# A change to a kernel

A Trainium2 kernel in Tile. Each change is traced through the code before it is run; then its result is given, and at the end why.

## The inputs

From the reference program:

~~~python
D_MODEL = 1024
BATCH = 1
SEQ = 1024
DEPTH = 1
RET_HEADS = 4
RET_DK = 128
RET_DV = 128
RET_CHUNK = 128
RET_FWD_DECAY_OFFSET = 5.0
RET_BWD_DECAY_OFFSET = 5.5
RET_THETA_BASE = 10000.0
DIFF_HEADS = 4
DIFF_DH = 64
DIFF_DV = 2 * DIFF_DH
Q_BLOCK = 128
N_BUCKETS = 32
MAX_DISTANCE = 128
N_EXPERTS = 16
EXPERT_FF = 1024
CAPACITY_FACTOR = 2
NORM_EPS = 1e-6
RET_QK_W = RET_HEADS * RET_DK
RET_V_W = RET_HEADS * RET_DV
DIFF_QK_W = DIFF_HEADS * DIFF_DH
DIFF_V_W = DIFF_HEADS * DIFF_DV
N_BRANCHES = 2
IN_SIZES = (RET_QK_W, RET_QK_W, RET_V_W, RET_V_W,
            DIFF_QK_W, DIFF_QK_W, DIFF_QK_W, DIFF_QK_W, DIFF_V_W,
            D_MODEL, D_MODEL)
IN_COLS = sum(IN_SIZES)
kernel_name = 'hybrid_retention_diffattn_ec_moe'
_drawn_inputs = setup_inputs
def setup_inputs(seed: int = 0) -> dict:
    key = jax.random.key(seed)
    ks = jax.random.split(key, 24)
    f32 = jnp.float32
    nrm = lambda k, shape, s: jax.random.normal(k, shape, f32) * s
    gain = lambda k, shape: 1.0 + 0.02 * jax.random.normal(k, shape, f32)
    L, D = DEPTH, D_MODEL
    return {
        'x': nrm(ks[0], (BATCH, SEQ, D), 1.0),
        'c': nrm(ks[1], (BATCH, D), 1.0),
        'w_ada': nrm(ks[2], (L, D, 6 * D), D ** -0.5),
        'b_ada': nrm(ks[3], (L, 6 * D), 0.01),
        'norm_mix_g': gain(ks[4], (L, D)),
        'w_in': nrm(ks[5], (L, D, IN_COLS), D ** -0.5),
        'ret_gn_g': gain(ks[6], (L, RET_V_W)),
        'diff_subln_g': gain(ks[7], (L, DIFF_DV)),
        'lambda_q1': nrm(ks[8], (L, DIFF_DH), 0.1),
        'lambda_k1': nrm(ks[9], (L, DIFF_DH), 0.1),
        'lambda_q2': nrm(ks[10], (L, DIFF_DH), 0.1),
        'lambda_k2': nrm(ks[11], (L, DIFF_DH), 0.1),
        'w_ret_out': nrm(ks[12], (L, RET_V_W, D), RET_V_W ** -0.5),
        'w_diff_out': nrm(ks[13], (L, DIFF_V_W, D), DIFF_V_W ** -0.5),
        'w_o': nrm(ks[14], (L, D, D), D ** -0.5),
        'rel_bias': nrm(ks[15], (N_BUCKETS, DIFF_HEADS), 0.5),
        'norm_ffn_g': gain(ks[16], (L, D)),
        'w_router': nrm(ks[17], (L, D, N_EXPERTS), D ** -0.5),
        'w_exp_gate': nrm(ks[18], (L, N_EXPERTS, D, EXPERT_FF), D ** -0.5),
        'w_exp_up': nrm(ks[19], (L, N_EXPERTS, D, EXPERT_FF), D ** -0.5),
        'w_exp_down': nrm(ks[20], (L, N_EXPERTS, EXPERT_FF, D), EXPERT_FF ** -0.5),
        'final_g': gain(ks[21], (D,)),
    }
def setup_inputs(seed=0):
    import zlib
    import numpy as np
    out = dict(_drawn_inputs(seed))
    spreads = {}
    factors = {'b_ada': 3.06,
     'norm_mix_g': 3.633,
     'ret_gn_g': 4.72,
     'diff_subln_g': 6.559,
     'lambda_q1': 3.116,
     'lambda_k1': 8.0,
     'lambda_q2': 8.0,
     'norm_ffn_g': 3.662,
     'final_g': 2.749}
    for name, (base, spread) in spreads.items():
        noise = np.random.default_rng([zlib.crc32(name.encode()), seed]).standard_normal(out[name].shape)
        drawn = base * np.exp(spread * noise) if base else spread * noise
        out[name] = __import__('jax').numpy.asarray(drawn.astype(out[name].dtype))
    for name, factor in factors.items():
        out[name] = (out[name] * factor).astype(out[name].dtype)
    return out
~~~

## The kernel

This version passes the check below. Parts that the changes do not touch are left out, as marked.

~~~python
import math
from contextlib import ExitStack
import numpy as np
import concourse.bass as bass
import concourse.tile as tile
from concourse import mybir
from concourse._compat import with_exitstack
F32 = mybir.dt.float32
F32R = mybir.dt.float32r
BF = mybir.dt.bfloat16
I32 = mybir.dt.int32
AF = mybir.ActivationFunctionType
OP = mybir.AluOpType
AX = mybir.AxisListType
PSUM = bass.MemoryType.PSUM
# ... lines 16 to 18 left out
NT = 8
# ... lines 20 to 33 left out
def shape_constants():
# ... lines 35 to 55 left out
    oh = np.zeros((32, 2048), _f)
    oh[bucket, np.arange(2047)] = 1.0
# ... lines 58 to 60 left out
    return {"k_tab": t, "k_dec": dec.reshape(128, 512), "k_cs": cs, "k_oh": oh, "k_cand": cand.reshape(128, 1120), "k_id": np.eye(128, dtype=_f)}
def lay_out(w):
    w_in = np.asarray(w["w_in"])[0]
    rq, rk, rv, rg, q1, q2, k1, k2, dv, gr, gd = np.split(
# ... lines 65 to 75 left out
    win = np.concatenate([blocks(pair(q1, q2)), blocks(pair(k1, k2)), wide(dv),
# ... lines 77 to 80 left out
    def col(v, n=8):
        return np.asarray(v).reshape(n, 128).T
    cols = np.concatenate([col(w["c"]), col(w["norm_mix_g"]), col(np.asarray(w["b_ada"])[0, 0:1024]),
# ... lines 84 to 87 left out
    return {
        "x": np.asarray(w["x"])[0], "w_ada": np.asarray(w["w_ada"])[0], "w_in": win, "w_out": wout,
        "w_o": np.asarray(w["w_o"])[0], "cols": cols, "lam": lam, "rows": rows,
        "gn": np.asarray(w["ret_gn_g"]), "rel_bias": np.asarray(w["rel_bias"]),
# ... lines 92 to 96 left out
def encoder_block(ctx: ExitStack, tc: tile.TileContext, a, out, lim=99, tap=None):
    nc = tc.nc
    V, A, G, T, SY = nc.vector, nc.scalar, nc.gpsimd, nc.tensor, nc.sync
    ctx.enter_context(tc.manual_schedule())
    def r32(ap):
        return ap.bitcast(F32)
    def mm(o, l, r, start, stop):
        T.matmul(o, l, r, start=start, stop=stop)
    def mm3(o, lh, ll, rh, rl, start, stop):
        mm(o, lh, rh, start, False)
        mm(o, lh, rl, False, False)
        mm(o, ll, rh, False, stop)
    def split(hi, lo, src):
        A.activation(hi, src, AF.Copy)
        V.tensor_tensor(lo, src, r32(hi), op=OP.subtract)
    def bcast_rows(ap, n=128):
        return bass.AP(tensor=ap.tensor, offset=ap.offset, ap=[[0, n]] + [list(d) for d in ap.ap[1:]])
    def rsqrt(pool, v, n, tg):
# ... lines 115 to 118 left out
        V.tensor_scalar(i[:], i[:], -1.0, float(0x5F3759DF), op0=OP.mult, op1=OP.add)
# ... lines 120 to 122 left out
        for s in range(3):
# ... lines 124 to 128 left out
            V.scalar_tensor_tensor(y[:], t[:], 1.5, r, op0=OP.add, op1=OP.mult)
            r = y[:]
        return y
    def rms(pool, q, tg):
        v = pool.tile([128, 1], F32, name=tg + "_v", bufs=2)
        V.tensor_scalar(v[:], q, 1.0 / D, EPS, op0=OP.mult, op1=OP.add)
        y = pool.tile([128, 1], F32, name=tg + "_y", bufs=2)
        A.activation(y[:], v[:], AF.Sqrt)
        m = pool.tile([128, 1], F32, name=tg + "_m", bufs=2)
        V.tensor_scalar(m[:], v[:], -0.5, None, op0=OP.mult)
        V.reciprocal(y[:], y[:])
        V.scalar_tensor_tensor(m[:], y[:], m[:], y[:], op0=OP.mult, op1=OP.mult)
        V.scalar_tensor_tensor(y[:], m[:], 1.5, y[:], op0=OP.add, op1=OP.mult)
        return y
    clock = [0]
    later = []
    def defer(n, f):
        later.append((clock[0] + n, f))
# ... lines 147 to 155 left out
    cp = ctx.enter_context(tc.tile_pool(name="cp", bufs=1))
    dp = ctx.enter_context(tc.tile_pool(name="dp", bufs=1, space=DRAM))
# ... lines 158 to 172 left out
    class Weights:
# ... lines 174 to 176 left out
        def ring(self, pool, tag, n):
            self.rings.append((pool, tag, n, []))
        def load(self):
            while self.loads < len(src):
                for pool, tag, n, q in self.rings:
                    if len(q) < n:
                        break
                    if q[0] < self.splits:
                        q.pop(0)
# ... lines 186 to 188 left out
                q.append(self.loads)
# ... lines 190 to 193 left out
        def split_to(self, n):
            while self.splits < min(n, self.loads):
                i = self.splits
                h = ws.tile([128, 1024], F32R, name="hi", bufs=HL)
                l = ws.tile([128, 1024], F32R, name="lo", bufs=HL)
                split(h[:], l[:], self.raw.pop(i)[:])
# ... lines 200 to 204 left out
        def take(self, n=1):
            self.held = self.taken
            self.split_to(self.held + HL)
            r = [self.hl.pop(self.taken + i) for i in range(n)]
            self.taken += n
            return r
    W = Weights()
    W.ring(ws, "raw", 2)
    cols = cp.tile([128, 33], F32, name="cols")
    SY.dma_start(cols[:], a["cols"])
    idt = cp.tile([128, 128], F32, name="idt")
    SY.dma_start(idt[:], a["k_id"])
    ident = idt[:]
    tab = cp.tile([128, C_N], F32, name="tab")
    aff = cp.tile([128, 8, 16], F32, name="aff")
    ones = cp.tile([128, 128], F32, name="ones")
    V.memset(ones[:], 1.0)
# ... lines 222 to 225 left out
    us = dp.tile([4, 2048], F32, name="us")
# ... lines 227 to 237 left out
    hctx = ctx.enter_context(ExitStack())
    hp = hctx.enter_context(tc.tile_pool(name="hp", bufs=1))
    hH = hp.tile([128, 8, 1024], F32R, name="hH")
    hL = hp.tile([128, 8, 1024], F32R, name="hL")
    pctx = ctx.enter_context(ExitStack())
    pp = pctx.enter_context(tc.tile_pool(name="pp", bufs=2, space=PSUM))
    RIGHT = "right"
    sctx = ctx.enter_context(ExitStack())
    sp = sctx.enter_context(tc.tile_pool(name="sp", bufs=1, side=RIGHT))
    sc = cp.tile([128, 8], F32, name="sc")
    A.activation(sc[:], cols[:, 0:8], AF.Silu)
    b1p = cp.tile([128, 8], F32, name="b1p")
    V.tensor_scalar(b1p[:], cols[:, 24:32], 1.0, None, op0=OP.add)
    wa = {}
    def load_wa(j):
        w = sp.tile([128, 8, 2, 128], F32, name="wada", bufs=3)
        for m in range(2):
            SY.dma_start(w[:, :, m, :], a["w_ada"][:, m * 1024 + j * 128:m * 1024 + (j + 1) * 128]
                         .rearrange("(k p) c -> p k c", p=128))
        wa[j] = w
    xT = sp.tile([128, 8, 1024], F32, name="xT")
# ... lines 259 to 270 stand in the diff
        for u in range(2):
            p = pp.tile([128, 4, 128], F32, name="t")
            for k in range(4):
                T.transpose(p[:, k, :], x[:, (u * 4 + k) * 128:(u * 4 + k + 1) * 128], ident)
            o = xT[:, u * 4:u * 4 + 4, t * 128:(t + 1) * 128]
            if u:
# ... lines 277 to 346 stand in the diff
    done = []
    def finish():
        while done:
            done.pop(0)()
    def proj_T(evac):
        (hi, lo), = W.take()
        for half in range(2):
            s = slice(half * 512, half * 512 + 512)
            p = pp.tile([128, 512], F32, name="mm")
            for g in range(4):
                if g == 0:
                    finish()
                for k in range(g * 2, g * 2 + 2):
                    c = slice(k * 128, k * 128 + 128)
                    mm3(p[:], hi[:, c], lo[:, c], hH[:, k, s], hL[:, k, s], k == 0, k == 7)
                if g == 3:
                    done.append(lambda p=p, half=half: evac(p, half))
                yield
    def proj_N(evac):
        hl2 = W.take(2)
        for t2 in range(4):
            p = pp.tile([128, 2, 256], F32, name="mm")
            for u in range(2):
                s = slice((t2 * 2 + u) * 128, (t2 * 2 + u) * 128 + 128)
                for g in range(2):
                    if u == 0 and g == 0:
                        finish()
                    for k in range(g * 4, g * 4 + 4):
                        hi, lo = hl2[g]
                        c = slice((k % 4) * 256, (k % 4) * 256 + 256)
                        mm3(p[:, u, :], hH[:, k, s], hL[:, k, s], hi[:, c], lo[:, c], k == 0, k == 7)
                    if u and g:
                        done.append(lambda p=p, t2=t2: evac(p, t2))
                    yield
    def evac_qk(i):
        f = 0.125 if i < 4 else 1.0
        dst = qs if i < 4 else ks
        def go(p, half):
            oh_ = evp.tile([128, 512], F32R, name="ev0")
            ol_ = evp.tile([128, 512], F32R, name="ev1")
            A.activation(oh_[:], p[:], AF.Copy, scale=f)
            V.scalar_tensor_tensor(ol_[:], p[:], f, r32(oh_[:]), op0=OP.mult, op1=OP.subtract)
            s = slice(half * 512, half * 512 + 512)
            def st():
                SY.dma_start(r32(dst[i % 4, 0, :, s]), r32(oh_[:]))
                SY.dma_start(r32(dst[i % 4, 1, :, s]), r32(ol_[:]))
            defer(2, st)
        return go
    def evac_v(c):
        def go(p, t2):
            oh_ = evp.tile([128, 2, 256], F32R, name="ev0")
            ol_ = evp.tile([128, 2, 256], F32R, name="ev1")
            split(oh_[:], ol_[:], p[:])
            def st():
                for l, o in ((0, oh_), (1, ol_)):
                    SY.dma_start(r32(vs[l, t2 * 256:(t2 + 1) * 256, c * 256:(c + 1) * 256])
                                 .rearrange("(t p) c -> p t c", p=128), r32(o[:]))
            defer(2, st)
        return go
    tiles = {}
    def evac_r(n, c):
        def go(p, t2):
            o = evp.tile([128, 2, 256], F32, name="ev0")
            if n in "vg":
                A.activation(o[:], p[:], AF.Copy)
            else:
                f = KSCALE if n == "k" else 1.0
                t1 = evp.tile([128, 2, 2, 2, 64], F32, name="ev1")
                for u in range(2):
                    t = t2 * 2 + u
                    px = p[:, u, :].rearrange("p (h d) -> p h d", h=4)
                    cb = tiles["cst"][:, t, None, 0:64].to_broadcast([128, 4, 64])
                    sb = tiles["cst"][:, t, None, 64:128].to_broadcast([128, 4, 64])
                    V.scalar_tensor_tensor(o[:, u, :].rearrange("p (h d) -> p h d", h=4), px, f, cb,
                                           op0=OP.mult, op1=OP.mult)
                    V.scalar_tensor_tensor(t1[:, u].rearrange("p h f d -> p (h f) d"), px, f, sb,
# ... lines 423 to 430 stand in the diff
    def gen_d():
        for i in range(3):
            for half in range(2):
                evac_qk(i)(pa[i][half], half)
                tick()
        for i in range(3, 8):
            yield from proj_T(evac_qk(i))
        for c in range(2):
            yield from proj_N(evac_v(c))
        for c in range(2):
            yield from proj_N(evac_r("v", c))
# ... lines 442 to 463 stand in the diff
        ls = sp.tile([128, 2], F32, name="ls")
        lj = sp.tile([128, 64], F32, name="lj")
        nlam = cp.tile([128, 1], F32, name="nlam")
        tiles["nlam"] = nlam
        def load_w(m, k2):
            w = sp.tile([128, 2, 1024], F32, name="wada", bufs=3)
            SY.dma_start(w[:], a["w_ada"][k2 * 256:(k2 + 1) * 256, (m + 2) * 1024:(m + 3) * 1024]
                         .rearrange("(k p) c -> p k c", p=128))
            return w
        order = [(m, k2) for m in range(4) for k2 in range(4)]
        wq = [load_w(*o) for o in order[:2]]
        yield
        for u in range(2):
            V.scalar_tensor_tensor(lj[:], lt[:, 2 * u], 1.0, lt[:, 2 * u + 1], op0=OP.mult, op1=OP.mult,
                                   accum_out=ls[:, u:u + 1])
        A.activation(ls[:], ls[:], AF.Exp)
        V.tensor_tensor(nlam[:], ls[:, 1:2], ls[:, 0:1], op=OP.subtract)
        V.tensor_scalar(nlam[:], nlam[:], -LAM_INIT, None, op0=OP.add)
        for m in range(4):
            ac = sp.tile([128, 1024], F32, name="ac2", bufs=2)
            br = sp.tile([1, 1024], F32, name="br")
            SY.dma_start(br[:], a["rows"][m:m + 1, :])
            for k2 in range(4):
                w = wq.pop(0)
                n = m * 4 + k2 + 2
                if n < 16:
                    wq.append(load_w(*order[n]))
                for u in range(2):
                    k = k2 * 2 + u
                    if k == 0:
                        V.tensor_scalar(ac[:], w[:, 0], sc[:, 0:1], None, op0=OP.mult)
                    else:
                        V.scalar_tensor_tensor(ac[:], w[:, u], sc[:, k:k + 1], ac[:], op0=OP.mult, op1=OP.add)
                yield
            yield
            for u in range(2):
                p = pp.tile([128, 512], F32, name="t")
                mm(p[0:1, :], ones[:, 0:1], ac[:, u * 512:(u + 1) * 512], True, True)
                V.tensor_tensor(br[:, u * 512:(u + 1) * 512], p[0:1, :], br[:, u * 512:(u + 1) * 512], op=OP.add)
            yield
            SY.dma_start(modrow[m:m + 1, :], br[:])
    def weave(main, side, nm, ns):
        i = j = 0
        for _ in main:
            i += 1
            tick()
            while j < ns and j * nm < i * ns:
                j += 1
                tick()
                if next(side, side) is side:
                    j = ns
        for _ in side:
# ... lines 516 to 522 stand in the diff
    nlam = tiles["nlam"]
    if lim < 2:
        return
    actx = ctx.enter_context(ExitStack())
    ap_ = actx.enter_context(tc.tile_pool(name="ap", bufs=1, side=RIGHT))
    cst = tiles["cst"] = ap_.tile([128, 8, 128], F32, name="cst")
    def gen_attn():
        hd, qd = {}, {}
        def load_h(h):
            strip = ap_.tile([128, 1920], F32, name="strip", bufs=1)
            SY.dma_start(strip[:], bass.AP(tensor=bs.tensor, offset=bs.offset + h * 128 * 2047 + 127,
                                           ap=[[2046, 128], [1, 1920]]))
            kk = []
            for s in range(2):
                kt = ap_.tile([128, 1024], F32R, name="kt", bufs=3)
                SY.dma_start(r32(kt[:]), r32(bass.AP(tensor=ks.tensor,
                             offset=ks.offset + h * 262144 + s * 65536, ap=[[131072, 2], [1024, 64], [1, 1024]])))
                kk.append(kt)
            hd[h] = (strip, kk)
        def load_v(h):
            vh = ap_.tile([128, 8, 128], F32R, name="vh")
            vl = ap_.tile([128, 8, 128], F32R, name="vl")
            for l, v in ((0, vh), (1, vl)):
                SY.dma_start(r32(v[:]), r32(vs[l, :, h * 128:(h + 1) * 128]).rearrange("(t p) c -> p t c", p=128))
            hd[h] += (vh, vl)
        def load_q(h, q2):
            qq = []
            for l in range(2):
                q = ap_.tile([128, 2, 256], F32R, name="qt%d" % l, bufs=2)
                for s in range(2):
                    SY.dma_start(r32(q[:, s]), r32(bass.AP(
                        tensor=qs.tensor, offset=qs.offset + h * 262144 + l * 131072 + s * 65536 + q2 * 256,
                        ap=[[0, 2], [1024, 64], [1, 256]])))
                qq.append(q)
            qd[h, q2] = qq
        load_h(0)
        load_q(0, 0)
        load_v(0)
        SY.dma_start(cst[:], a["k_cs"])
        def scores(i):
            h, q2, b = i
            qb = q2 * 2 + b
            strip, kk = hd[h][:2]
            qq = qd[h, q2]
            ps = []
            for s in range(2):
                p = pp.tile([128, 1024], F32, name="big")
                for f in range(2):
                    for l in range(2):
                        mm(p[:, f * 512:(f + 1) * 512], qq[l][:, s, b * 128:(b + 1) * 128],
# ... lines 573 to 617 stand in the diff
            p = pp.tile([128, 512], F32, name="t")
            for k in range(8):
                ah, al = at[h, q2][k // 4]
                mm3(p[:, 0:256], vh[:, k], vl[:, k], ah[:, k % 4], al[:, k % 4], k == 0, k == 7)
            y = ap_.tile([128, 256], F32, name="y")
            A.activation(y[:], p[:, 0:256], AF.Copy)
            defer(2, lambda: SY.dma_start(yds[h, :, q2 * 256:(q2 + 1) * 256], y[:]))
        its = [(h, q2, b) for h in range(4) for q2 in range(4) for b in range(2)]
# ... lines 626 to 631 stand in the diff
                if b == 1 and n + 1 < 32:
# ... lines 633 to 653 stand in the diff
                yield from proj_N(evac_r(n, c))
    weave(gen_r(), gen_attn(), 96, 99)
    finish()
    flush()
    actx.close()
    if lim < 3:
        return
    rctx = ctx.enter_context(ExitStack())
    rp = rctx.enter_context(tc.tile_pool(name="rp", bufs=1, side=RIGHT))
    def gen_ret():
        gsub = rp.tile([128, 1], F32, name="gsub")
        V.tensor_scalar(gsub[:], cols[:, 32:33], 1.0 - LAM_INIT, None, op0=OP.mult)
        dec = rp.tile([128, 512], F32, name="dec")
        gnb = rp.tile([128, 512], F32, name="gnb")
        st = [rp.tile([128, 4, 2, 128], F32, name="st%d" % n) for n in range(8)]
        sf = rp.tile([128, 4, 128], F32, name="sf")
        ys = [(h, slice(f * 512, f * 512 + 512)) for h in range(4) for f in range(2)]
        def load_y(u):
            h, c = ys[u]
            y = rp.tile([128, 512], F32, name="lq", bufs=2)
            SY.dma_start(y[:], yds[h, :, c])
# ... lines 675 to 678 left out
        for u in range(8):
# ... lines 680 to 682 left out
            A.activation(y[:], y[:], AF.Square)
            yield
            p = pp.tile([128, 512], F32, name="t")
            mm(p[0:1, :], ones[:, 0:1], y[:], True, True)
            sr = rp.tile([1, 512], F32, name="lg", bufs=2)
            A.activation(sr[:], p[0:1, :], AF.Copy)
            defer(2, lambda u=u, sr=sr: SY.dma_start(ssd[0:1, u * 512:(u + 1) * 512], sr[:]))
            yield
        def norm_scale():
# ... lines 692 to 695 left out
            V.tensor_scalar(sm_[:], sm_[:], 1.0 / 128, EPS, op0=OP.mult, op1=OP.add)
# ... lines 697 to 734 left out
        for n in range(7, -1, -1):
# ... lines 736 to 739 left out
            for f, cc in ((0, C_KDF), (1, C_KDB)):
                G.tensor_tensor(vd[:, :, f, :], v3, tab[:, cc:cc + 4, None].to_broadcast([128, 4, 128]), op=OP.mult)
            kh = rp.tile([128, 512], F32R, name="kh")
            kl = rp.tile([128, 512], F32R, name="kl")
            split(kh[:], kl[:], o["k"][:])
# ... lines 745 to 750 left out
            split(vh[:], vl[:], vd[:].rearrange("p h f e -> p h (f e)"))
            next(side, None)
            yield
            p = pp.tile([128, 4, 2, 128], F32, name="big")
            for h in range(4):
                c = slice(h * 128, h * 128 + 128)
                mm3(p[:, h].rearrange("p f e -> p (f e)"), kh[:, c], kl[:, c], vh[:, h], vl[:, h], True, True)
            next(side, None)
            yield
            A.activation(st[n][:, :, 0, :], p[:, :, 0, :], AF.Copy)
            if n:
                for h in range(4):
                    V.scalar_tensor_tensor(st[n - 1][:, h, 1, :], st[n][:, h, 1, :], GB128[h], p[:, h, 1, :],
                                           op0=OP.mult, op1=OP.add)
        for _ in side:
            yield
        def last(n, y):
            p = pp.tile([128, 4, 128], F32, name="t")
            for h in range(4):
                T.transpose(p[:, h, :], y[:, h, :], ident)
            yo = rp.tile([128, 4, 128], F32, name="yo")
            A.activation(yo[:], p[:], AF.Copy)
            defer(2, lambda: SY.dma_start(yrs[:, :, n * 128:(n + 1) * 128].rearrange("h e c -> e h c"), yo[:]))
        prev = None
        for n in range(8):
# ... lines 776 to 778 left out
            for x in "kq":
                p = pp.tile([128, 4, 128], F32, name="t")
                for h in range(4):
                    T.transpose(p[:, h, :], o[x][:, h * 128:(h + 1) * 128], ident)
                th[x] = rp.tile([128, 4, 128], F32R, name="th" + x)
                tl[x] = rp.tile([128, 4, 128], F32R, name="tl" + x)
                split(th[x][:], tl[x][:], p[:])
# ... lines 786 to 788 left out
            for f, sr in ((0, sf[:]), (1, st[n][:, :, 1, :])):
                split(sth[:, :, f * 128:f * 128 + 128], stl[:, :, f * 128:f * 128 + 128], sr)
            yield
            p = pp.tile([128, 4, 128], F32, name="t")
            for h in range(4):
                mm3(p[:, h, :], th["k"][:, h], tl["k"][:, h], th["q"][:, h], tl["q"][:, h], True, True)
            sm = rp.tile([128, 512], F32, name="vd")
            V.tensor_tensor(sm[:], p[:].rearrange("p h c -> p (h c)"), dec[:], op=OP.mult)
            if n < 7:
                for h in range(4):
                    V.scalar_tensor_tensor(sf[:, h, :], sf[:, h, :], GF128[h], st[n][:, h, 0, :],
                                           op0=OP.mult, op1=OP.add)
# ... lines 801 to 803 left out
            split(sh[:], sl[:], sm[:])
            vh = rp.tile([128, 512], F32R, name="kh")
            vl = rp.tile([128, 512], F32R, name="kl")
            split(vh[:], vl[:], o["v"][:])
# ... lines 808 to 810 left out
            pc = pp.tile([128, 4, 2, 128], F32, name="big")
            for h in range(4):
                mm3(pc[:, h].rearrange("p f e -> p (f e)"), th["q"][:, h], tl["q"][:, h], sth[:, h], stl[:, h],
                    True, True)
            sg = rp.tile([128, 512], F32, name="sg")
            A.activation(sg[:], o["g"][:], AF.Sigmoid)
            G.tensor_tensor(sg[:], sg[:], o["g"][:], op=OP.mult)
            G.tensor_tensor(sg[:], sg[:], gnb[:], op=OP.mult)
            yield
            pi = pp.tile([128, 4, 128], F32, name="t")
            for h in range(4):
                c = slice(h * 128, h * 128 + 128)
                mm3(pi[:, h, :], sh[:, c], sl[:, c], vh[:, c], vl[:, c], True, True)
            y = rp.tile([128, 4, 128], F32, name="y", bufs=2)
            A.activation(y[:], pi[:], AF.Copy)
            yield
            for f, cc in ((0, C_QDF), (1, C_QDB)):
                for h in range(4):
                    V.scalar_tensor_tensor(y[:, h, :], pc[:, h, f, :], tab[:, cc + h:cc + h + 1], y[:, h, :],
                                           op0=OP.mult, op1=OP.add)
# ... lines 831 to 839 left out
            V.tensor_scalar(ve[:], mv[:, :, 1], EPS, None, op0=OP.add)
            r = rsqrt(rp, ve[:], 4, "gr")
            yield
            for h in range(4):
                V.tensor_scalar(y[:, h, :], y[:, h, :], mv[:, h, 0:1], r[:, h:h + 1], op0=OP.subtract, op1=OP.mult)
            G.tensor_tensor(y[:], y[:], sg[:].rearrange("p (h e) -> p h e", h=4), op=OP.mult)
# ... lines 846 to 850 left out
    def evac_g(i):
        def go(p, half):
            o = evp.tile([128, 512], F32, name="ev0")
            A.activation(o[:], p[:], AF.Sigmoid)
            defer(2, lambda: SY.dma_start(gts[i, :, half * 512:half * 512 + 512], o[:]))
# ... lines 856 to 859 left out
    def load_br(half):
        s = slice(half * 512, half * 512 + 512)
        for nm, sr in (("r", yrs), ("d", ydn)):
# ... lines 863 to 865 left out
            for u in range(2):
                raw = op1.tile([128, 2, 512], F32, name="yraw", bufs=2)
                SY.dma_start(raw[:], sr[u * 2:u * 2 + 2, :, s].rearrange("h e c -> e h c"))
                raws.append(raw)
            yield
            yield
            for u in range(2):
                split(hh[:, u * 2:u * 2 + 2], ll[:, u * 2:u * 2 + 2], raws[u][:])
# ... lines 874 to 892 left out
    weave(gen_g(), gen_side(), 126, 145)
# ... lines 894 to 906 left out
    W.ahead()
    e1 = ctx.enter_context(tc.tile_pool(name="e1", bufs=1))
    pp = ctx.enter_context(tc.tile_pool(name="pq", bufs=1, space=PSUM))
# ... lines 910 to 914 left out
    def rows_in():
# ... lines 916 to 918 left out
        gf = op2.tile([128, 1024], F32, name="xr", bufs=2)
# ... lines 920 to 922 left out
    def out_tile(t, ps, quick):
        E2 = V if quick else G
        rows = slice(t * 128, (t + 1) * 128)
        xr = op2.tile([128, 1024], F32, name="xr", bufs=2)
        SY.dma_start(xr[:], a["x"][rows, :])
        x1 = op2.tile([128, 1024], F32, name="x1", bufs=2)
        V.tensor_tensor(x1[:], ps[:], ga1[:], op=OP.mult)
        yield 1
        E2.tensor_tensor(x1[:], x1[:], xr[:], op=OP.add)
        yield 0 if quick else 2
        sq = op2.tile([128, 1], F32, name="sq", bufs=2)
        A.activation(xr[:], x1[:], AF.Square, accum_out=sq[:])
        SY.dma_start(acc[rows, :], x1[:])
        yield 1
        V.tensor_scalar(sq[:], sq[:], 1.0 / D, EPS, op0=OP.mult, op1=OP.add)
# ... lines 938 to 941 left out
        E2.tensor_tensor(h2[:], h2[:], B2[:], op=OP.add)
# ... lines 943 to 945 left out
        for w in range(2):
            p = pp.tile([128, 4, 128], F32, name="t", bufs=2)
            for k in range(4):
                T.transpose(p[:, k, :], h2[:, (w * 4 + k) * 128:(w * 4 + k + 1) * 128], ident)
            A.activation(h2T[:, w * 4:w * 4 + 4, :], p[:], AF.Copy)
        yield 1
        p = pp.tile([128, 512], F32, name="t", bufs=2)
        for k in range(8):
            mm(p[:, 0:16], h2T[:, k, :], wrt[:, k, :], k == 0, k == 7)
# ... lines 955 to 960 left out
        A.activation(ex[:], p[:, 0:16], AF.Exp, bias=mx[:], accum_out=z[:])
# ... lines 962 to 964 left out
    def step_tails():
        for e in list(tails):
# ... lines 967 to 969 left out
            while True:
                n = next(e[0], None)
                if n is None:
# ... lines 973 to 979 left out
    for half in range(2):
        mh = op1.tile([128, 8, 512], F32R, name="mh")
        ml = op1.tile([128, 8, 512], F32R, name="ml")
        def merge(j, p):
            g = gq.pop((half, j))
            V.tensor_tensor(g[:], p[:], g[:], op=OP.mult)
            G.tensor_tensor(g[:, 0], g[:, 0], g[:, 1], op=OP.add)
            return g
        def merge2(j, g):
            split(mh[:, j], ml[:, j], g[:, 0])
        m1, m2 = [], []
        for j in range(8):
            (hi, lo), = W.take()
            p = pp.tile([128, 2, 512], F32, name="big", bufs=3)
            if j < 7:
                load_gates(half, j + 1)
            for u, nm in enumerate("rd"):
                for k in range(4):
                    c = slice((u * 4 + k) * 128, (u * 4 + k + 1) * 128)
                    mm3(p[:, u], hi[:, c], lo[:, c], br[nm][0][:, k], br[nm][1][:, k], k == 0, k == 3)
                if u == 0 and m1:
                    jj, pp_ = m1.pop()
                    m2.append((jj, merge(jj, pp_)))
                elif u and m2:
                    merge2(*m2.pop())
                step_tails()
                if j == 0 and u == 0:
                    W.load()
            m1.append((j, p))
            if half == 0 and j == 2:
                gf = rows_in()
            if half == 0 and j == 4:
                V.scalar_tensor_tensor(A2[:], A2[:], 1.0, gf[:], op0=OP.add, op1=OP.mult)
                W.ring(e1, "eraw", 10)
                W.load()
        jj, pp_ = m1.pop()
# ... lines 1016 to 1019 left out
        for tg in range(2):
            ps = [pp.tile([128, 1024], F32, name="big", bufs=3) for u in range(2)]
            for k in range(8):
                (hi, lo), = W.take()
                for u in range(2):
                    c = slice((tg * 2 + u) * 128, (tg * 2 + u) * 128 + 128)
                    for f in range(2):
                        w = slice(f * 512, f * 512 + 512)
                        mm3(ps[u][:, w], mh[:, k, c], ml[:, k, c], hi[:, w], lo[:, w], k == 0, k == 7)
# ... lines 1029 to 1031 left out
            for u in range(2):
                t = half * 4 + tg * 2 + u
                tails.append([out_tile(t, ps[u], t >= 6), u])
# ... lines 1035 to 1045 left out
    ep = ctx.enter_context(tc.tile_pool(name="ep", bufs=1, side=RIGHT))
    W.ring(ep, "eraw2", 11)
    W.load()
    W.ahead()
# ... lines 1050 to 1057 left out
    V.tensor_copy(onb[:], ones[:])
    for it in range(10):
# ... lines 1060 to 1064 left out
        p = pp.tile([128, 512], F32, name="t", bufs=2)
        for g in range(8):
            mm(p[:, 0:112], onb[:], cm[:, g].rearrange("p j e -> p (j e)"), g == 0, g == 7)
# ... lines 1068 to 1071 left out
        V.tensor_reduce(ji[:], cn[:].rearrange("p j e -> p e j"), axis=AX.X, op=OP.add)
# ... lines 1073 to 1083 left out
    V.tensor_tensor(m2[0][:, :, 6:13, :], ge[:, :, 1:8, :], ge[:, :, 0:7, :], op=OP.add)
    V.tensor_tensor(m2[1][:, :, 5:13, :], m2[0][:, :, 5:13, :], m2[0][:, :, 3:11, :], op=OP.add)
    V.tensor_tensor(m2[0][:, :, 5:13, :], m2[1][:, :, 5:13, :], m2[1][:, :, 1:9, :], op=OP.add)
    p = pp.tile([128, 512], F32, name="t", bufs=2)
    mm(p[:, 0:256], tri[:], ge[:].rearrange("p f g e -> p (f g e)"), True, False)
    mm(p[:, 0:256], onb[:], m2[0][:, :, 4:12, :], False, False)
    mm(p[:, 128:256], onb[:], m2[0][:, 0, 12:13, :].to_broadcast([128, 8, 16]), False, True)
# ... lines 1091 to 1093 left out
    slot = tkp.tile([128, 128], F32, name="slot")
    V.scalar_tensor_tensor(s2[:], p[:, 128:256], -4096.0, gef[:, 1], op0=OP.add, op1=OP.mult)
    V.scalar_tensor_tensor(s1[:], p[:, 0:128], -4096.0, gef[:, 0], op0=OP.add, op1=OP.mult)
    V.scalar_tensor_tensor(slot[:], s1[:], 4096.0, s2[:], op0=OP.add, op1=OP.add)
    pay = tkp.tile([128, 8, 16, 5], BF, name="pay")
    G.tensor_copy(pay[:, :, :, 0], tab[:, C_G:C_G + 8, None].to_broadcast([128, 8, 16]))
    G.tensor_copy(pay[:, :, :, 1], tab[:, C_PIDX:C_PIDX + 1, None].to_broadcast([128, 8, 16]))
    G.tensor_copy(pay[:, :, :, 2], aff[:])
    af1 = tkp.tile([128, 8, 16], F32, name="af1")
    G.tensor_tensor(af1[:], aff[:], pay[:, :, :, 2], op=OP.subtract)
    G.tensor_copy(pay[:, :, :, 3], af1[:])
    G.tensor_tensor(af1[:], af1[:], pay[:, :, :, 3], op=OP.subtract)
    G.tensor_copy(pay[:, :, :, 4], af1[:])
# ... lines 1107 to 1109 left out
    def pick(e, eng):
        o = ep.tile([128, 8, 128], BF, name="oh", bufs=2)
# ... lines 1112 to 1115 left out
        p = pp.tile([128, 512], F32, name="t", bufs=2)
        for g in range(8):
            mm(p[:, 0:5], o[:, g], pay[:, g, e, :], g == 0, g == 7)
# ... lines 1119 to 1121 left out
        V.scalar_tensor_tensor(ix[:], s[:, 0:1], 128.0, s[:, 1:2], op0=OP.mult, op1=OP.add)
        V.tensor_tensor(s[:, 6:7], s[:, 3:4], s[:, 4:5], op=OP.add)
        V.tensor_tensor(s[:, 7:8], s[:, 2:3], s[:, 6:7], op=OP.add)
        IX[e], GT[e] = ix, s
        XG[e] = ep.tile([128, 1024], F32, name="xg", bufs=2)
        G.indirect_dma_start(out=XG[e][:], out_offset=None, in_=h2s[:],
                             in_offset=bass.IndirectOffsetOnAxis(ap=ix[:, :1], axis=0))
    def turn(sr, nm, into, e):
        h = ep.tile([128, 8, 128], F32R, name=nm + "h", bufs=2)
        l = ep.tile([128, 8, 128], F32R, name=nm + "l", bufs=2)
        for w in range(2):
            p = pp.tile([128, 4, 128], F32, name="t", bufs=2)
            for k in range(4):
                T.transpose(p[:, k, :], sr[:, (w * 4 + k) * 128:(w * 4 + k + 1) * 128], ident)
            split(h[:, w * 4:w * 4 + 4], l[:, w * 4:w * 4 + 4], p[:])
        into[e] = h, l
    def product(get, at):
        p = pp.tile([128, 1024], F32, name="big", bufs=3)
        xx = get()
        for k in range(8):
            for f in at.get(k, ()):
                f()
            (hi, lo), = W.take()
            for f in range(2):
                s = slice(f * 512, f * 512 + 512)
                mm3(p[:, s], xx[0][:, k], xx[1][:, k], hi[:, s], lo[:, s], k == 0, k == 7)
        return p
    def silu(e, p):
        AC[e] = ep.tile([128, 1024], F32, name="ac", bufs=2)
        A.activation(AC[e][:], p[:], AF.Silu)
    def times(e, p):
        V.tensor_tensor(AC[e][:], p[:], AC[e][:], op=OP.mult)
    def scatter(e, p):
        y = ep.tile([128, 1024], F32, name="yo", bufs=2)
        V.scalar_tensor_tensor(y[:], p[:], GT[e][:, 7:8], ga2[:], op0=OP.mult, op1=OP.mult)
        G.indirect_dma_start(out=acc[:], out_offset=bass.IndirectOffsetOnAxis(ap=IX[e][:, :1], axis=0),
                             in_=y[:], in_offset=None, compute_op=OP.add)
# ... lines 1159 to 1161 left out
    turn(XG[0], "x", X, 0)
    nxt = pick(1, G)
    pg = product(lambda: X[0], {1: [lambda: next(nxt, None)], 4: [lambda: next(nxt, None)]})
    pd = None
    for e in range(NE):
        more = e + 1 < NE
        at = {0: [lambda: silu(e, pg)]}
        if e == 0:
            at[1] = at.pop(0)
        if pd is not None:
            at.setdefault(1, []).append(lambda: scatter(e - 1, pd))
        if more:
            at.setdefault(5, []).append(lambda: turn(XG[e + 1], "x", X, e + 1))
# ... lines 1175 to 1187 left out
    for t in range(8):
        xo.append(ep.tile([128, 1024], F32, name="eraw2", bufs=11))
# ... lines 1190 to 1196 left out
    for t in range(8):
        r2 = f_sum(t + 1) if t < 7 else None
# ... lines 1199 to 1222 left out
~~~

## The check

Each version is built for the chip and then run in the instruction-level simulator with its race detector on. The run must end, and the outputs must be finite and agree with the reference within bounds. A version can fail by a data race, a semaphore race, a deadlock, NaN or inf, wrong values, a read of memory that it has not written, or a refusal by the build. The simulator fills memory that was never written with NaN and refuses most reads of bytes that still belong to an earlier tile. Tile gives a tile its slot at its first write; tiles of one tag take their slots in the order in which the code first writes them, while other ready work may be reordered; a deadlock over slots is found when the kernel is built.

## Change 1, to the kernel above

~~~diff
--- before.py
+++ after.py
@@ -259,12 +259,12 @@
     ssq = sp.tile([128, 8], F32, name="ssq")
     xt = {}
     def load_x(t):
-        xt[t] = sp.tile([128, 1024], F32, name="xt", bufs=3)
+        xt[t] = sp.tile([128, 1024], F32, name="xt", bufs=4)
         SY.dma_start(xt[t][:], a["x"][t * 128:(t + 1) * 128, :])
+    ssy = {}
     def x_sum(t):
         junk = sp.tile([128, 1024], F32, name="ac2", bufs=2)
         A.activation(junk[:], xt[t][:], AF.Square, accum_out=ssq[:, t:t + 1])
-        return rms(sp, ssq[:, t:t + 1], "xr")
     def x_turn(t, r):
         x = xt[t]
         V.tensor_scalar(x[:], x[:], r[:], None, op0=OP.mult)
@@ -277,70 +277,88 @@
                 A.activation(o, p[:], AF.Copy)
             else:
                 V.tensor_copy(o, p[:])
-    for t in range(3):
+    XB = 4
+    for t in range(XB):
         load_x(t)
-    r = x_sum(0)
+    x_sum(0)
+    x_sum(1)
+    r = rms(sp, ssq[:, 0:1], "xr")
     for t in range(NT):
-        r2 = x_sum(t + 1) if t + 1 < NT else None
+        if t + 2 < NT:
+            x_sum(t + 2)
+        r2 = rms(sp, ssq[:, t + 1:t + 2], "xr") if t + 1 < NT else None
         x_turn(t, r)
         r = r2
-        if t + 3 < NT:
-            load_x(t + 3)
-        elif t == 5:
+        if t + XB < NT:
+            load_x(t + XB)
+        elif t == 4:
             W.load()
             load_wa(0)
         else:
-            load_wa(t - 5)
-    first = W.take(3)
+            load_wa(t - 4)
+    rb = sp.tile([32, 4], F32, name="rb")
+    SY.dma_start(rb[:], a["rel_bias"])
     SY.dma_start(tab[:], a["k_tab"])
+    for u in range(4):
+        if u % 2 == 0:
+            uo = sp.tile([4, 1024], F32, name="xt", bufs=4)
+        oh = sp.tile([32, 512], F32, name="oh")
+        SY.dma_start(oh[:], a["k_oh"][:, u * 512:(u + 1) * 512])
+        p = pp.tile([128, 512], F32, name="t")
+        mm(p[0:4, :], rb[:], oh[:], True, True)
+        A.activation(uo[:, u % 2 * 512:(u % 2 + 1) * 512], p[0:4, :], AF.Copy)
+        if u % 2:
+            SY.dma_start(us[:, u // 2 * 1024:(u // 2 + 1) * 1024], uo[:])
     A1 = cp.tile([128, 8], F32, name="A1")
     B1 = cp.tile([128, 8], F32, name="B1")
     wac = {}
-    def products(j, g):
-        if g == 0:
-            wac[j] = [sp.tile([128, 2, 128], F32, name="ac", bufs=4) for u in range(2)]
-        w, ac = wa[j], wac[j]
-        for k in range(g * 4, g * 4 + 4):
+    def products(j):
+        ac = wac[j] = [sp.tile([128, 2, 128], F32, name="ac", bufs=4) for u in range(2)]
+        w = wa[j]
+        for k in range(8):
             if k < 2:
-                V.tensor_scalar(ac[k][:], w[:, k], sc[:, k:k + 1], None, op0=OP.mult)
+                A.activation(ac[k][:], w[:, k], AF.Copy, scale=sc[:, k:k + 1])
             else:
                 V.scalar_tensor_tensor(ac[k % 2][:], w[:, k], sc[:, k:k + 1], ac[k % 2][:], op0=OP.mult, op1=OP.add)
-        if g:
-            V.tensor_tensor(ac[0][:], ac[0][:], ac[1][:], op=OP.add)
+        V.tensor_tensor(ac[0][:], ac[0][:], ac[1][:], op=OP.add)
+    def rows_sum(j):
+        p = pp.tile([128, 4, 128], F32, name="t")
+        for m in range(2):
+            mm(p[:, 0, m:m + 1], wac[j][0][:, m, :], ones[:, 0:1], True, True)
+        return p
     pa = [[None] * 2 for i in range(3)]
     pa[0] = [pp.tile([128, 512], F32, name="mm") for u in range(2)]
-    pa[0] = [p[:] for p in pa[0]]
     for i in range(1, 3):
         p = pp.tile([128, 2, 512], F32, name="big")
         pa[i] = [p[:, 0], p[:, 1]]
-    products(0, 0)
-    products(0, 1)
+    products(0)
+    ps = rows_sum(0)
+    first = None
     for j in range(8):
-        p = pp.tile([128, 4, 128], F32, name="t")
-        for m in range(2):
-            mm(p[:, 0, m:m + 1], wac[j][0][:, m, :], ones[:, 0:1], True, True)
-        if j < 7:
-            products(j + 1, 0)
-        V.tensor_tensor(B1[:, j:j + 1], p[:, 0, 0:1], cols[:, 16 + j:17 + j], op=OP.add)
-        V.tensor_scalar(A1[:, j:j + 1], p[:, 0, 1:2], b1p[:, j:j + 1], cols[:, 8 + j:9 + j],
+        V.tensor_tensor(B1[:, j:j + 1], ps[:, 0, 0:1], cols[:, 16 + j:17 + j], op=OP.add)
+        V.tensor_scalar(A1[:, j:j + 1], ps[:, 0, 1:2], b1p[:, j:j + 1], cols[:, 8 + j:9 + j],
                         op0=OP.add, op1=OP.mult)
         for u in range(2):
             s = slice(u * 512, u * 512 + 512)
             A.activation(xT[:, j, s], xT[:, j, s], AF.Identity, scale=A1[:, j:j + 1], bias=B1[:, j:j + 1])
             A.activation(hH[:, j, s], xT[:, j, s], AF.Copy)
         if j < 7:
-            products(j + 1, 1)
-        if j + 3 < 8:
-            load_wa(j + 3)
+            products(j + 1)
+        if j + 4 < 8:
+            load_wa(j + 4)
+        if first is None:
+            first = W.take(3)
         for u in range(2):
             s = slice(u * 512, u * 512 + 512)
-            V.tensor_tensor(hL[:, j, s], xT[:, j, s], r32(hH[:, j, s]), op=OP.subtract)
+            (G if u else V).tensor_tensor(hL[:, j, s], xT[:, j, s], r32(hH[:, j, s]), op=OP.subtract)
+        if j < 7:
+            ps = rows_sum(j + 1)
         c = slice(j * 128, j * 128 + 128)
         for u in range(2):
             s = slice(u * 512, u * 512 + 512)
             for i in range(3):
                 hi, lo = first[i]
-                mm3(pa[i][u], hi[:, c], lo[:, c], hH[:, j, s], hL[:, j, s], j == 0, j == 7)
+                mm3(pa[i][u][:], hi[:, c], lo[:, c], hH[:, j, s], hL[:, j, s], j == 0, j == 7)
     if tap:
         for j in range(8):
             SY.dma_start(tap["hT"][j], xT[:, j, :])
@@ -423,8 +441,8 @@
                                            op0=OP.mult, op1=OP.mult)
                 ox = o[:].rearrange("p u (h f d) -> p (u h) f d", h=2, f=2)
                 tx = t1[:].rearrange("p u h f d -> p (u h) f d")
-                V.tensor_tensor(ox[:, :, 0], ox[:, :, 0], tx[:, :, 1], op=OP.subtract)
-                V.tensor_tensor(ox[:, :, 1], ox[:, :, 1], tx[:, :, 0], op=OP.add)
+                G.tensor_tensor(ox[:, :, 0], ox[:, :, 0], tx[:, :, 1], op=OP.subtract)
+                G.tensor_tensor(ox[:, :, 1], ox[:, :, 1], tx[:, :, 0], op=OP.add)
             defer(2, lambda: SY.dma_start(rs[n][t2 * 256:(t2 + 1) * 256, c * 256:(c + 1) * 256]
                                           .rearrange("(t p) c -> p t c", p=128), o[:]))
         return go
@@ -442,22 +460,6 @@
     def spread(h):
         SY.dma_start(bs[h], bass.AP(tensor=us.tensor, offset=us.offset + h * 2048, ap=[[0, 128], [1, 2047]]))
     def gen_mod():
-        rb = sp.tile([32, 4], F32, name="rb")
-        SY.dma_start(rb[:], a["rel_bias"])
-        for u in range(4):
-            if u % 2 == 0:
-                uo = sp.tile([4, 1024], F32, name="xt", bufs=3)
-            oh = sp.tile([32, 512], F32, name="oh")
-            SY.dma_start(oh[:], a["k_oh"][:, u * 512:(u + 1) * 512])
-            yield
-            p = pp.tile([128, 512], F32, name="t")
-            mm(p[0:4, :], rb[:], oh[:], True, True)
-            A.activation(uo[:, u % 2 * 512:(u % 2 + 1) * 512], p[0:4, :], AF.Copy)
-            if u % 2:
-                defer(2, lambda u=u, uo=uo: SY.dma_start(us[:, u // 2 * 1024:(u // 2 + 1) * 1024], uo[:]))
-        yield
-        yield
-        yield
         spread(0)
         lt = sp.tile([128, 4, 64], F32, name="lt")
         SY.dma_start(lt[:], bass.AP(tensor=a["lam"].tensor, offset=a["lam"].offset, ap=[[0, 128], [64, 4], [1, 64]]))
@@ -516,7 +518,7 @@
             j += 1
             tick()
         print("steps", i, j) if lim < 99 else None
-    weave(gen_d(), gen_mod(), 96, 36)
+    weave(gen_d(), gen_mod(), 90, 30)
     finish()
     flush()
     sctx.close()
@@ -573,45 +575,43 @@
                            kk[s][:, f * 512:(f + 1) * 512], l == 0, l == 1)
                 ps.append(p)
             return ps
-        def soft(i, ps):
+        def soft(i, s, p):
             h, q2, b = i
             qb = q2 * 2 + b
             strip = hd[h][0]
-            pr = []
-            for s in range(2):
-                e = ap_.tile([128, 1024], F32, name="e", bufs=5)
-                m = ap_.tile([128, 1], F32, name="m", bufs=4)
-                V.tensor_tensor_reduce(e[:], ps[s][:], strip[:, 896 - 128 * qb:1920 - 128 * qb], scale=1.0,
-                                       scalar=-3.0e38, op0=OP.add, op1=OP.max, accum_out=m[:])
-                V.tensor_scalar(m[:], m[:], -1.0, None, op0=OP.mult)
-                z = ap_.tile([128, 1], F32, name="z", bufs=4)
-                A.activation(e[:], e[:], AF.Exp, bias=m[:], accum_out=z[:])
-                pr.append((e, z))
-            return pr
+            e = ap_.tile([128, 1024], F32, name="e", bufs=5)
+            m = ap_.tile([128, 1], F32, name="m", bufs=4)
+            V.tensor_tensor_reduce(e[:], p[:], strip[:, 896 - 128 * qb:1920 - 128 * qb], scale=1.0,
+                                   scalar=-3.0e38, op0=OP.add, op1=OP.max, accum_out=m[:])
+            V.tensor_scalar(m[:], m[:], -1.0, None, op0=OP.mult)
+            return e, m
+        def expo(em):
+            e, m = em
+            z = ap_.tile([128, 1], F32, name="z", bufs=4)
+            A.activation(e[:], e[:], AF.Exp, bias=m[:], accum_out=z[:])
+            return e, z
         def combine(pr):
             rr = []
             for s, (e, z) in enumerate(pr):
                 r = ap_.tile([128, 1], F32, name="r", bufs=4)
                 V.reciprocal(r[:], z[:])
-                if s:
-                    V.tensor_tensor(r[:], r[:], nlam[:], op=OP.mult)
                 rr.append(r)
+            V.tensor_tensor(rr[1][:], rr[1][:], nlam[:], op=OP.mult)
             (e0, _), (e1, _) = pr
-            V.tensor_scalar(e0[:], e0[:], rr[0][:], None, op0=OP.mult)
+            A.activation(e0[:], e0[:], AF.Copy, scale=rr[0][:])
             V.scalar_tensor_tensor(e0[:], e1[:], rr[1][:], e0[:], op0=OP.mult, op1=OP.add)
             return e0
         at = {}
-        def turn(i, e0):
+        def turn(i, e0, u):
             h, q2, b = i
-            if b == 0:
+            if b == 0 and u == 0:
                 at[h, q2] = [[ap_.tile([128, 4, 256], F32R, name="at%d" % l, bufs=3) for l in range(2)]
                              for u in range(2)]
-            for u in range(2):
-                p = pp.tile([128, 4, 128], F32, name="t")
-                for k in range(4):
-                    T.transpose(p[:, k, :], e0[:, (u * 4 + k) * 128:(u * 4 + k + 1) * 128], ident)
-                o = slice(b * 128, b * 128 + 128)
-                split(at[h, q2][u][0][:, :, o], at[h, q2][u][1][:, :, o], p[:])
+            p = pp.tile([128, 4, 128], F32, name="t")
+            for k in range(4):
+                T.transpose(p[:, k, :], e0[:, (u * 4 + k) * 128:(u * 4 + k + 1) * 128], ident)
+            o = slice(b * 128, b * 128 + 128)
+            split(at[h, q2][u][0][:, :, o], at[h, q2][u][1][:, :, o], p[:])
         def pv(i):
             h, q2, _ = i
             vh, vl = hd[h][2:4]
@@ -626,6 +626,10 @@
         soon = {}
         for n in range(34):
             i = its[n] if n < 32 else None
+            if n >= 2 and its[n - 2][2]:
+                pv(its[n - 2])
+                if its[n - 2][1:] == (3, 1) and i:
+                    load_v(i[0])
             if i:
                 h, q2, b = i
                 ps = scores(i)
@@ -633,21 +637,21 @@
                     load_q(*its[n + 1][:2])
             yield
             if i:
-                pr = soft(i, ps)
+                e0, e1 = soft(i, 0, ps[0]), soft(i, 1, ps[1])
+                e0 = expo(e0)
+            if 1 <= n <= 32:
+                for u in range(2):
+                    turn(its[n - 1], soon[n - 1], u)
+            if i:
+                e1 = expo(e1)
                 if (q2, b) == (0, 0) and h < 3:
                     spread(h + 1)
                 if (q2, b) == (3, 1) and h < 3:
                     load_h(h + 1)
             yield
-            if n >= 2 and its[n - 2][2]:
-                pv(its[n - 2])
-                if its[n - 2][1:] == (3, 1) and n < 32:
-                    load_v(h)
-            if 1 <= n <= 32:
-                turn(its[n - 1], soon.pop(n - 1))
             yield
             if i:
-                soon[n] = combine(pr)
+                soon[n] = combine((e0, e1))
     def gen_r():
         for n in "kqg":
             for c in range(2):
~~~

### Trace

**1. Hunks in order.**
- 259: `xt` goes from 3 to 4 slots (+4 KiB in `sp`). `ssy` is new and unused. `x_sum` no longer returns `rms`.
- 277: `XB = 4` loads up front, sums run two ahead, and `load_wa(0..3)` is issued at t = 4..7. The `rb`/`oh`/`uo` block moves here. `products` takes k<2 on ScalarE. `rows_sum` holds a `t` PSUM tile over the turn of the loop. `load_wa(j + 4)` replaces `j + 3`, `W.take(3)` moves inside the loop, and half of `hL` goes to GpSimd.
- 423: the rotary combine goes to GpSimd, SBUF operands `o` and `t1`.
- 442: the `us` block leaves `gen_mod`.
- 516: weave numbers 90, 30.
- 573 to 653: attention splits `soft` into `soft`/`expo`, moves `pv` and `load_v` to the top of the trip, puts `turn` between the two exponentials, and gives `combine` a ScalarE scale.

**2. `xt` ring.** `load_x(0..3)` fill slots 0..3. At t = 0, `x_turn(0)` reads xt[0], then `load_x(4)` takes slot 0. t = 3 gives `load_x(7)` slot 3 after `x_turn(3)`. Sums: `x_sum(0)` and `x_sum(1)` come before the loop, t = 0 sums 2, t = 5 sums 7. xt[t + 2] is always loaded by then: at t = 2, xt[4] was loaded in trip 0; at t = 5, xt[7] in trip 3. `uo` takes slots 0 and 1 after `x_turn(4)` and `x_turn(5)`. This ring is sound.

**3. `ssq` values.** `rms` of column t+1 is called in trip t, and its sum was written by `x_sum(t + 1)` in trip t−1, or before the loop for columns 0 and 1. Every column is written before it is read.

**4. `wada` ring: does it hold four?** The tile line in `load_wa` is `w = sp.tile([128, 8, 2, 128], F32, name="wada", bufs=3)`, and it lies outside every hunk. `gen_mod`'s `load_w` also says `bufs=3`. The old loop issued `load_wa(0)` at t = 5, then 1 and 2 at t = 6 and 7: three tiles for three slots. The new loop goes through:
- t = 4: `W.load()`, `load_wa(0)`, slot 0.
- t = 5: `load_wa(1)`, slot 1.
- t = 6: `load_wa(2)`, slot 2.
- t = 7: `load_wa(3)`, a fourth tile, which needs the slot of wa[0].

The slot of wa[0] is given up only after its readers, all in `products(0)`. That call stands below the `rel_bias` block, so the first DMA of `load_wa(3)` waits for instructions that come later in the code.

**5. Is that wait only a delay, or a cycle?** A late release alone could be served by other engines running on, so the SP queue must be followed. After `load_wa(3)` the SP queue carries `SY.dma_start(rb[:], a["rel_bias"])`, the `tab` load and `SY.dma_start(oh[:], ...)`. The code runs under `tc.manual_schedule()`, so each queue is taken in the written order.
- SP: `load_wa(3)` waits for the release of wa[0]. `rb` and `oh` stand behind it.
- TensorE: `mm(p[0:4, :], rb[:], oh[:], True, True)` waits for `rb` and `oh`.
- ScalarE: `A.activation(uo[...], p[0:4, :], AF.Copy)` waits for that matmul. Behind it in ScalarE's queue stands `A.activation(ac[k][:], w[:, k], AF.Copy, scale=sc[:, k:k + 1])` of `products(0)`. The Trainium skill's PSUM page describes the ScalarE queue as strict FIFO, so it cannot pass.
- VectorE: k = 2 reads `ac[0]`, written by that ScalarE activation, so it waits as well.
- Release of wa[0]: needs all of these reads.

The chain closes: `load_wa(3)` → release of wa[0] → `products(0)` on ScalarE → `uo` copy → matmul → `oh`/`rb` DMA → behind `load_wa(3)` on SP. It is a cycle.

**6. Could reordering open it?** If ready work were allowed past the stuck DMA, `rb` and `oh` could go first, being other tags with free slots; then `products(0)` would run and release slot 0. This depends on `manual_schedule` permitting such a pass. Its name and the hand-woven `defer`/`tick` order speak against that. The body of `manual_schedule` is not printed, so some doubt stays.

**7. Loop loads after that.** In trip j, `products(j + 1)` precedes `load_wa(j + 4)`, which wants the slot of wa[j+1]. With j = 0, load 4 takes slot 1 after `products(1)`. With j = 3, load 7 takes the slot of wa[4] after `products(4)`. These are in order. Only the preloaded fourth one is ahead of its release.

**8. `ac`, `first`, `pa`.** `ac` has 4 slots and two tiles per j; when `products(j+1)` writes its pair, the pair of j−1 is already consumed. `first` is taken in trip 0 before its matmuls. `pa[0]` now holds tiles, and `pa[i][u][:]` works for a tile or an AP. The GpSimd `hL` half has only SBUF operands, so the rule that GpSimd cannot access PSUM is kept. The same holds for the rotary combine, which reads `o` and `t1`.

**9. `us` before `spread(0)`.** The two `us` stores are now issued before `gen_mod` starts, and `spread(0)` reads the DRAM tile `us`. It is a pool tile whose dependency is tracked, so the missing yields cost only time.

**10. Attention.** At n = 3, `pv(its[1])` comes first, then `turn(its[2])` allocates new `at` tiles; of 3 slots the second new tile takes the slot of the u = 0 tile of its[1], already read by `pv`. At n = 9, `pv(its[7])` precedes `load_v(1)`, and hd[1] was set by `load_h(1)` at n = 7. At n = 32, `i` is None, and `turn(its[31])` still runs; n = 33 runs `pv(its[31])`. `e` has 5 slots: trip n writes tiles 2n and 2n+1, while those of n−1 are live, four in all. `m`, `z` and `r` at 4 slots cover two trips. The numbers and order hold.

**11. Space.** Growth is 4 KiB from `xt`; the totals of `cp`, `ws` and `evp` are partly left out, so no total can be formed.

**12. Weighing.** The fault met first is the slot cycle of steps 4 and 5: four `wada` tiles preloaded into three slots, with the `rb`/`oh` loads queued behind the fourth and ScalarE's `uo` copy standing in front of the reads that would free it. The expected result is a deadlock, found when the kernel is built. The remaining doubt is reordering on SP and the unprinted space total.

Verdict before the run: it deadlocks (chance of passing: 8 in 100).

### Result

The version deadlocked.

~~~text
DeadlockException: Deadlock detected!
Tile wada_331 (needed by I-332, InstDMACopy from kernel.py::255) is waiting for a slot of tag 'wada' (without tag= or offset=, a tile's tag is its name) of pool 'sp' (bufs=3); all of that tag's slots are held by wada_263, wada_290, wada_315.
If the tiles on a line above must be live at the same time, raise bufs= for their tag or give some of them another tag.
  line 1225, in kernel: r = run_bass_kernel_spmd(build(arrays), [arrays], core_ids=[0])
  line 1215, in build: with tile.TileContext(nc) as tc:
~~~

## Trying a fix

Steps 4 and 5 found this fault: `wada_331` is `load_wa(3)` at t = 7, and `wada_263`, `wada_290`, `wada_315` are wa[0] to wa[2]. The fourth load must be issued after `products(0)`; a fourth slot would instead cost 8 KiB with no printed total.

~~~diff
--- before.py
+++ after.py
@@ -295,5 +295,5 @@
             W.load()
             load_wa(0)
-        else:
+        elif t < 7:
             load_wa(t - 4)
     rb = sp.tile([32, 4], F32, name="rb")
@@ -333,4 +333,5 @@
         pa[i] = [p[:, 0], p[:, 1]]
     products(0)
+    load_wa(3)
     ps = rows_sum(0)
     first = None
~~~

Only three `wada` tiles precede the `rb` and `oh` loads, so these and the `uo` copies can run. `load_wa(3)` then follows the reads of wa[0], and each `load_wa(j + 4)` already follows `products(j + 1)`. No memory is added. What remains is a fault the deadlock hid, such as the ScalarE copies with a per-partition scale. This seems unlikely. Chance of passing: 86 in 100.

The patched version passed the check.

The run confirms that issuing `load_wa(3)` after `products(0)` ends the deadlock, and that the version then fits and agrees with the reference; it was not run on a chip. The patch cures the fault for the check. It gives up no overlap: with three slots the fourth `wada` load could not start before the reads of wa[0] in `products(0)`, which stand after the `rel_bias` block. The try says too much with "must be issued after `products(0)`". By the chain of step 5, a place behind the `rel_bias` block and before `products(0)` would also do, since `products(0)` needs nothing queued on SP behind that load; this too is untested. The `ScalarE` scales and other hunks were not tested alone.

## Why change 1 failed

With `bufs=3` for `wada`, a fourth request may be placed only where the earlier tile whose slot it takes can be read for the last time without anything queued behind that request. The rule comes from slot reuse together with the written order that `tc.manual_schedule()` keeps on each queue: here a slot is free only after its tile's last reader, and what is queued behind the waiting load cannot pass it. Before the change, the prologue made three requests for three slots, each loop load followed the readers of the tile it replaced, and the `rb` and `oh` loads stood in `gen_mod`, after all of them.

On a chip. The build stops while the instructions are being ordered, so no program exists and nothing reaches a chip.

The trace in hindsight. The verdict of a deadlock was right. Steps 4 and 5 decided it. The message confirms that no reordering opened the cycle, the doubt of step 6, which rested on the unprinted effect of `manual_schedule`. Step 10 is false in one count: "those of n−1 are live, four in all". `combine` at the end of trip n−1 has already issued the last read of `e1`, and only `e0` is kept in `soon`, so three tiles still have reads ahead. Five slots hold either way. The space total that step 11 left open is settled by the patched version, which keeps `xt` at `bufs=4` and passed.

To carry over. When a change deepens a prefetch, count the requests issued before the first tile's last reader against `bufs` in the unchanged tile line. If they exceed it, follow what is queued behind the blocked load and check whether that reader depends on it.
